# A change to a kernel

A Trainium2 kernel in Tile for eight cores. Each change is traced through the code before it is run; then its result is given, and at the end why.

## The inputs

From the reference program:

~~~python
D_MODEL = 1024
BATCH = 1
SEQ = 1024
DEPTH = 2
N_MIXERS = 2
N_A = (DEPTH + 1) // 2
N_B = DEPTH // 2
N_META = 16
EXPAND = 2
E_CONV = EXPAND * D_MODEL
CONV_WIDTH = 3
E_MLSTM = EXPAND * D_MODEL
N_HEADS = 4
DV = E_MLSTM // N_HEADS
DK = DV // 2
QK = N_HEADS * DK
CHUNK = 64
RMS_EPS = 1e-6
kernel_name = "hybrid_shortconv_mlstm_interleaved"
_drawn_inputs = setup_float32
def setup_float32(seed: int = 0) -> dict:
    key = jax.random.key(0)
    ks = jax.random.split(key, 12)
    f32 = jnp.float32
    x = jax.random.normal(ks[0], (BATCH, SEQ, D_MODEL), f32)
    meta_tokens = jax.random.normal(ks[1], (N_META, D_MODEL), f32)
    norm_w = 1.0 + 0.05 * jax.random.normal(ks[2], (DEPTH, D_MODEL), f32)
    conv_in_w = jax.random.normal(ks[3], (N_A, D_MODEL, 4 * E_CONV), f32) * D_MODEL ** -0.5
    conv_w = jax.random.normal(ks[4], (N_A, CONV_WIDTH, E_CONV), f32) * CONV_WIDTH ** -0.5
    conv_out_w = jax.random.normal(ks[5], (N_A, E_CONV, D_MODEL), f32) * E_CONV ** -0.5
    n_in = 2 * QK + 3 * E_MLSTM + 2 * N_HEADS
    mlstm_in_w = jax.random.normal(ks[6], (N_B, D_MODEL, n_in), f32) * D_MODEL ** -0.5
    i_bias = 0.1 * jax.random.normal(ks[7], (N_B, N_HEADS), f32)
    f_bias = jnp.linspace(3.0, 6.0, N_HEADS, dtype=f32)[None, :] + 0.1 * jax.random.normal(ks[8], (N_B, N_HEADS), f32)
    mlstm_gate_b = jnp.concatenate([i_bias, f_bias], axis=-1)
    mlstm_head_norm_w = 1.0 + 0.05 * jax.random.normal(ks[9], (N_B, E_MLSTM), f32)
    mlstm_out_w = jax.random.normal(ks[10], (N_B, E_MLSTM, D_MODEL), f32) * E_MLSTM ** -0.5
    final_norm_w = 1.0 + 0.05 * jax.random.normal(ks[11], (D_MODEL,), f32)
    return {"x": x, "meta_tokens": meta_tokens, "norm_w": norm_w, "conv_in_w": conv_in_w,
            "conv_w": conv_w, "conv_out_w": conv_out_w, "mlstm_in_w": mlstm_in_w,
            "mlstm_gate_b": mlstm_gate_b, "mlstm_head_norm_w": mlstm_head_norm_w,
            "mlstm_out_w": mlstm_out_w, "final_norm_w": final_norm_w}
def setup_float32(seed=0):
    import zlib
    import numpy as np
    out = dict(_drawn_inputs(seed))
    spreads = {}
    factors = {'mlstm_head_norm_w': 4.128}
    for name, (base, spread) in spreads.items():
        noise = np.random.default_rng([zlib.crc32(name.encode()), seed]).standard_normal(out[name].shape)
        drawn = base * np.exp(spread * noise) if base else spread * noise
        out[name] = __import__('jax').numpy.asarray(drawn.astype(out[name].dtype))
    for name, factor in factors.items():
        out[name] = (out[name] * factor).astype(out[name].dtype)
    return out
def setup_inputs():
    return {k: jnp.asarray(v).astype(jnp.bfloat16) for k, v in setup_float32(0).items()}
~~~

## The kernel

This version passes the check below.

~~~python
from concourse import mybir
import concourse.bass as bass
from concourse.libnrt import PhysicalAddress, TRN2_NUM_CORES_PER_NODE, get_dma_mask_from_physical
from concourse.kernels.custom_comms.subchip_allgather import plan
BF = mybir.dt.bfloat16
F32 = mybir.dt.float32
AF = mybir.ActivationFunctionType
OP = mybir.AluOpType
ENG = mybir.EngineType
GROUPS = [list(range(8))]
EPS = 1e-6
BIG = 1e30
CH1 = [(0, 400, ((16, 0, 0, 384),)), (400, 320, ((0, 3, 0, 256), (256, 5, 0, 64))), (720, 320, ((0, 5, 64, 64), (64, 6, 0, 256)))]
NP = 80
TBLK = [(0, 1), (3, 2), (4, 5), (7, 6)]
def input_shard_spec():
    return {}
def kernel(tc, ins, outs):
    nc = tc.nc
    with (
        tc.manual_schedule(engines={ENG.PE, ENG.SP, ENG.DVE, ENG.Activation}),
        tc.sbuf_pool(name="c", bufs=1) as cp,
        tc.psum_pool(name="ps", bufs=8) as pp,
    ):
        _body(tc, nc, ins, outs[0], cp, pp)
def _body(tc, nc, ins, out, cp, pp):
    x, meta = ins["x"], ins["meta_tokens"]
    v_, s_, g_, t_ = nc.vector, nc.scalar, nc.gpsimd, nc.tensor
    l1_cm = tc.sbuf_pool(name="l1", bufs=1)
    l1 = l1_cm.__enter__()
    w_cm = tc.sbuf_pool(name="w1", bufs=2)
    wp = w_cm.__enter__()
    def ps(name="ps", dtype=F32, n=512, tag="ps"):
        return pp.tile([128, n], dtype, tag=tag, name=name, bufs=6 if tag == "ps" else 2)
    xs = l1.tile([128, 3, 1024], BF, name="xs")
    xw = l1.tile([NP, 1024], BF, name="xw")
    ms = l1.tile([128, 128], BF, name="ms")
    rowsA = l1.tile([16, 128], BF, name="rowsA")
    rowsB = l1.tile([10, 128], BF, name="rowsB")
    mo = l1.tile([2, 1024], BF, name="mo")
    xr = x[0].rearrange("(i p) d -> p i d", p=128)
    nc.sync.dma_start(out=xs[:, 0, :], in_=xr[:, 0, :])
    nc.sync.dma_start(out=ms[:], in_=meta.rearrange("t (c f) -> (t c) f", f=128))
    nc.sync.dma_start(out=xs[:, 1, :], in_=xr[:, 1, :])
    nc.sync.dma_start(out=xs[:, 2, :], in_=xr[:, 2, :])
    nc.sync.dma_start(out=rowsA[:], in_=ins["norm_w"].rearrange("l (k p) -> (l k) p", p=128))
    pid = nc.sync.partition_id()
    par = nc.sync.snap(pid % 2)
    head = nc.sync.snap(pid // 2)
    W1 = l1.tile([128, 8, 4, 256], BF, name="W1")
    ciw = ins["conv_in_w"][0].rearrange("(k p) c -> p k c", p=128)
    def ldw1(g):
        nc.sync.dma_start(out=W1[:, :, g, :], in_=ciw[:, :, bass.ds(g * 2048 + pid * 256, 256)])
    nc.sync.dma_start(out=xw[:], in_=x[0, bass.ds(pid * NP + 384, NP), :])
    nc.sync.dma_start(out=mo[:], in_=meta[bass.ds(pid * 2, 2), :])
    ldw1(1)
    ldw1(2)
    nc.sync.dma_start(
        out=rowsB[0:6, :],
        in_=ins["conv_w"][0, :, bass.ds(pid * 256, 256)].rearrange("j (m p) -> j m p", p=128),
    )
    ldw1(3)
    ldw1(0)
    for hf in range(2):
        nc.sync.dma_start(
            out=rowsB[6 + 2 * hf:8 + 2 * hf, :],
            in_=ins["mlstm_head_norm_w"][0, bass.ds(head * 512 + (par * 256 if hf == 0 else 256 - par * 256), 256)].rearrange("(m p) -> m p", p=128),
        )
    wo1 = l1.tile([128, 16, 1024], BF, name="wo1")
    cow = ins["conv_out_w"][0].rearrange("(k p) d -> p k d", p=128)
    xo = l1.tile([128, 1024], BF, name="xo")
    W2 = cp.tile([128, 8, 1666], BF, name="W2")
    gb = cp.tile([128, 2], BF, name="gb")
    wo2 = cp.tile([128, 4, 1024], BF, name="wo2")
    wfo = cp.tile([128, 128], BF, name="wfo")
    OV, OG, OK, OQ, OO, OZ = 0, 256, 258, 386, 642, 1154
    def late_loads():
        for q in range(4):
            nc.sync.dma_start(out=wo1[:, 4 * q:4 * q + 4, :], in_=cow[:, 4 * q:4 * q + 4, :])
        nc.sync.dma_start(out=xo[:], in_=x[0, bass.ds(pid * 128, 128), :])
        miw = ins["mlstm_in_w"][0].rearrange("(k p) c -> p k c", p=128)
        def ld2(off, n, src):
            nc.sync.dma_start(out=W2[:, :, off:off + n], in_=miw[:, :, bass.ds(src, n)])
        ld2(OK, 128, head * 256 + par * 128 + 1024)
        ld2(OV, 256, head * 512 + par * 256 + 2048)
        ld2(OG, 1, head + 8192)
        ld2(OG + 1, 1, head + 8196)
        ld2(OQ, 128, head * 256 + par * 128)
        ld2(OQ + 128, 128, head * 256 - par * 128 + 128)
        for o, b in ((OO, 4096), (OZ, 6144)):
            ld2(o, 256, head * 512 + par * 256 + b)
            ld2(o + 256, 256, head * 512 - par * 256 + (b + 256))
    def later_loads():
        gbw = ins["mlstm_gate_b"]
        nc.sync.dma_start(out=gb[:, 0:1], in_=gbw[0:1, bass.ds(head, 1)].partition_broadcast(128))
        nc.sync.dma_start(out=gb[:, 1:2], in_=gbw[0:1, bass.ds(head + 4, 1)].partition_broadcast(128))
        mow = ins["mlstm_out_w"][0]
        nc.sync.dma_start(out=wo2[:, 0:2, :], in_=mow[bass.ds(head * 512 + par * 256, 256), :].rearrange("(k p) d -> p k d", p=128))
        nc.sync.dma_start(out=wo2[:, 2:4, :], in_=mow[bass.ds(head * 512 - par * 256 + 256, 256), :].rearrange("(k p) d -> p k d", p=128))
        nc.sync.dma_start(out=wfo[:], in_=ins["final_norm_w"].rearrange("(o d) -> o d", o=1)[:, bass.ds(pid * 128, 128)].partition_broadcast(128))
    onesb = cp.tile([128, 512], BF, name="onesb")
    mhalf = cp.tile([128, 4], F32, name="mhalf")
    ss = cp.tile([128, 20], F32, name="ss")
    rst = cp.tile([128, 9], F32, name="rst")
    B8 = cp.tile([128, 128], F32, name="B8")
    tiny = cp.tile([128, 1], F32, name="tiny")
    idf = cp.tile([128, 128], F32, name="idf")
    idb = cp.tile([128, 128], BF, name="idb")
    cols = cp.tile([128, 40], F32, name="cols")
    nw0, nw1 = cols[:, 0:8], cols[:, 8:16]
    cw = lambda j, m: cols[:, 16 + 2 * j + m:17 + 2 * j + m]
    hw = lambda ch: cols[:, 22 + ch:23 + ch]
    moT = cp.tile([128, 16], F32, name="moT")
    uT = l1.tile([128, 8, 400], BF, name="uT")
    up = l1.tile([128, 8, NP], BF, name="up")
    uR = l1.tile([128, 8, 8, NP], BF, name="uR")
    onesf = cp.tile([128, 128], F32, name="onesf")
    pc = l1.tile([128, 2, 1042], F32, name="pc")
    def sumsq(src, c, mid, w=1024, n=128):
        scr = wp.tile([128, 1024], BF, tag="scr", name="scr")
        if mid > 0:
            v_.scalar_tensor_tensor(out=scr[0:n, 0:mid], in0=src[:, 0:mid], scalar=1.0 / 1024, in1=src[:, 0:mid], op0=OP.mult, op1=OP.mult, accum_out=ss[0:n, c:c + 1])
        if mid < w:
            scr = wp.tile([128, 1024], BF, tag="scr2", name="scr2", bufs=1)
            s_.activation(out=scr[0:n, mid:w], in_=src[:, mid:w], func=AF.Square, scale=1.0 / 32, accum_out=ss[0:n, 10 + c:11 + c])
    def comb(c):
        v_.scalar_tensor_tensor(out=rst[:, c:c + 1], in0=ss[:, c:c + 1], scalar=EPS, in1=ss[:, 10 + c:11 + c], op0=OP.add, op1=OP.add)
    def pw(lo, hi):
        g_.tensor_tensor(out=rst[:, lo:hi], in0=rst[:, lo:hi], in1=mhalf[:, 0:hi - lo], op=OP.pow)
    def scale(src, c, n=128):
        v_.tensor_scalar(out=src, in0=src, scalar1=rst[0:n, c:c + 1], scalar2=None, op0=OP.mult)
    def evac(pt_, w, ks, eng):
        for j, k in enumerate(ks):
            dst = uT[:, k, 16:16 + w]
            if eng == 0:
                s_.activation(out=dst, in_=pt_[:, w * j:w * j + w], func=AF.Copy, scale=nw0[:, k:k + 1])
            else:
                v_.tensor_scalar(out=dst, in0=pt_[:, w * j:w * j + w], scalar1=nw0[:, k:k + 1], scalar2=None, op0=OP.mult)
    v_.memset(onesb[:], 1.0)
    v_.memset(mhalf[:], -0.5)
    v_.memset(ss[:], 0.0)
    v_.memset(onesf[:], 1.0)
    v_.memset(pc[:, :, 0:2], 0.0)
    vpid = nc.vector.partition_id()
    vpar = nc.vector.snap(vpid % 2)
    gpid = nc.gpsimd.partition_id()
    gpar = nc.gpsimd.snap(gpid % 2)
    s_.activation(out=tiny[:], in_=mhalf[:, 0:1], func=AF.Silu)
    wps = ps("warm", tag="tp")
    warm = lambda n: [t_.matmul(wps[:], lhsT=onesb[:, 0:128], rhs=onesb[:], start=True, stop=True, skip_group_check=True) for _ in range(n)]
    warm(12)
    g_.memset(idf[:], 0.0)
    g_.affine_select(out=idf[:], in_=idf[:], compare_op=OP.not_equal, fill=1.0, base=0,
                     pattern=[[-1, 128]], channel_multiplier=1)
    g_.memset(B8[:], 1.0)
    b8v = B8[:].rearrange("p (a b) -> p a b", b=8)
    g_.affine_select(out=b8v, in_=b8v, compare_op=OP.is_ge, fill=0.0, base=0, pattern=[[-8, 16], [0, 8]], channel_multiplier=1)
    g_.affine_select(out=b8v, in_=b8v, compare_op=OP.is_ge, fill=0.0, base=7, pattern=[[8, 16], [0, 8]], channel_multiplier=-1)
    v_.tensor_copy(out=idb[:], in_=idf[:])
    sumsq(xs[:, 0, :], 0, 512)
    sumsq(ms[:], 2, 128, 128)
    comb(0)
    pw(0, 1)
    sumsq(xs[:, 1, :], 1, 384)
    comb(1)
    pw(1, 2)
    sumsq(xs[:, 2, :], 3, 512)
    scale(xs[:, 0, :], 0)
    comb(3)
    pw(3, 4)
    pts = [ps("ptr", BF, 1024) for _ in range(4)]
    def tr(i):
        for k in range(8):
            t_.transpose(pts[k // 2][:, 384 * (k % 2) + 128 * i:384 * (k % 2) + 128 * i + 128], xs[:, i, 128 * k:128 * k + 128], idb[:])
    tr(0)
    msp = ps("msp", tag="tp")
    t_.matmul(msp[:, 0:1], lhsT=B8[:], rhs=ss[:, 2:3], start=True, stop=True, skip_group_check=True)
    cpt = ps("cpt", BF, 1024)
    t_.transpose(cpt[:, 0:16], rowsA[:, :], idb[0:16, 0:16])
    sumsq(xw[:], 4, 0, n=NP)
    scale(xs[:, 1, :], 1)
    tr(1)
    v_.tensor_copy(out=cols[:, 0:16], in_=cpt[:, 0:16])
    v_.tensor_scalar(out=rst[:, 2:3], in0=msp[:, 0:1], scalar1=EPS, scalar2=None, op0=OP.add)
    pw(2, 3)
    scale(xs[:, 2, :], 3)
    tr(2)
    evac(pts[0], 384, (0, 1), 1)
    evac(pts[1], 384, (2, 3), 0)
    scale(ms[:], 2)
    pm = ps("pm", BF, 1024)
    t_.transpose(pm[:, 0:128], ms[:], idb[:])
    evac(pts[2], 384, (4, 5), 1)
    v_.tensor_tensor(out=uT[:, :, 0:16], in0=pm[:, 0:128].rearrange("p (t c) -> p c t", c=8),
                     in1=nw0.unsqueeze(2).to_broadcast([128, 8, 16]), op=OP.mult)
    evac(pts[3], 384, (6, 7), 0)
    comb(4)
    pw(4, 5)
    def own_piece():
        scale(xw[:], 4, NP)
        pt_ = ps("ptr", BF, 1024, tag="tp")
        for k in range(8):
            t_.transpose(pt_[:, NP * k:NP * k + NP], xw[:, 128 * k:128 * k + 128], idb[0:NP, 0:NP])
        v_.tensor_tensor(out=up[:], in0=pt_[:, 0:8 * NP].rearrange("p (k t) -> p k t", t=NP),
                         in1=nw0.unsqueeze(2).to_broadcast([128, 8, NP]), op=OP.mult)
        v_.tensor_copy(out=wo1[:, 0, 0:1], in_=up[:, 7, NP - 1:NP])
        cc.remote_dma_broadcast_einops(uR[:], up[:], remote_sem=cc.sems[2], repeat="R p k t -> S p R k t")
        late_loads()
    gs = l1.tile([128, 2, 8, 130], BF, name="gs")
    gg = l1.tile([128, 2, 8, 130], BF, name="gg")
    U = cp.tile([128, 128], F32, name="U")
    sel = cp.tile([16, 4, 128], F32, name="sel")
    selc = cp.tile([16, 4], F32, name="selc")
    mk = cp.tile([128, 2, 4, 128], F32, name="mk")
    tri = cp.tile([128, 128], F32, name="tri")
    pt = cp.tile([128, 2], F32, name="pt")
    sp = cp.tile([128, 2], F32, name="sp")
    spn = cp.tile([128, 2], F32, name="spn")
    tt = cp.tile([16, 4], F32, name="tt")
    ri = cp.tile([16, 1], F32, name="ri")
    def const_a():
        g_.affine_select(out=U[:], in_=onesf[:], compare_op=OP.is_ge, fill=0.0, base=0,
                         pattern=[[1, 128]], channel_multiplier=-1)
        g_.iota(ri[:], pattern=[[0, 1]], base=0, channel_multiplier=1, allow_small_or_imprecise_dtypes=True)
        v_.memset(pt[:, 0:1], 0.0)
        v_.memset(pt[:, 1:2], 1.0)
        v_.tensor_scalar(out=tri[:], in0=U[:], scalar1=BIG, scalar2=-BIG, op0=OP.mult, op1=OP.add)
        v_.tensor_copy(out=sp[:, 0:1], in_=pt[:, bass.ds(vpar, 1)])
        v_.tensor_scalar(out=sp[:, 1:2], in0=sp[:, 0:1], scalar1=-1.0, scalar2=1.0, op0=OP.mult, op1=OP.add)
        v_.tensor_scalar(out=spn[:], in0=sp[:], scalar1=-BIG, scalar2=None, op0=OP.mult)
    def const_b(par_):
        for i in (0, 1):
            a, b = (sp[:, 1 - i:2 - i], sp[:, i:i + 1])
            nb = spn[:, 1 - i:2 - i]
            if par_ == 0:
                v_.tensor_scalar(out=mk[:, 0, i, :], in0=tri[:], scalar1=a, scalar2=None, op0=OP.mult)
                v_.tensor_scalar(out=mk[:, 1, i, :], in0=tri[:], scalar1=b, scalar2=nb, op0=OP.mult, op1=OP.add)
            else:
                v_.tensor_copy(out=mk[:, :, 2 + i, :], in_=mk[:, :, i, :])
    def const_c():
        for i, (t0, t1) in enumerate(TBLK):
            v_.tensor_scalar(out=tt[:, i:i + 1], in0=sp[0:16, 0:1], scalar1=float(t1 - t0), scalar2=float(1 + t0), op0=OP.mult, op1=OP.add)
        v_.tensor_scalar(out=selc[:], in0=tt[:], scalar1=ri[:, 0:1], scalar2=None, op0=OP.is_equal)
        v_.tensor_copy(out=sel[:], in_=selc[:].unsqueeze(2).to_broadcast([16, 4, 128]))
    def p1_mm(m, c, g):
        (c0, n, _) = CH1[c]
        a = ps(f"p1_{g}")
        late = (m, c, g) == (0, 0, 1)
        for k in range(8):
            rhs = uR[:, 4 * c - 4:4 * c, k, :] if c > 0 else uT[:, k, 16:400] if late else uT[:, k, :]
            t_.matmul(a[:, 16 if late else 0:n], lhsT=W1[:, k, g, 128 * m:128 * m + 128], rhs=rhs, start=k == 0, stop=k == 7, skip_group_check=late)
        for k in range(8 if late else 0):
            t_.matmul(a[:, 0:16], lhsT=W1[:, k, g, 128 * m:128 * m + 128], rhs=uT[:, k, 0:16], start=False, stop=k == 7, skip_group_check=True)
        return a
    with tc.collective(replica_groups=GROUPS, shared_outs=[gg[:], uR[:]], sems=3) as cc:
        def stage(m, c, hooks={}):
            (c0, n, segs) = CH1[c]
            hook = lambda g: [f() for f in hooks.get(g, ())]
            a1 = p1_mm(m, c, 1)
            csb = wp.tile([128, 400], F32, tag="csb", name="csb")
            s_.activation(out=csb[:, 0:n], in_=a1[:, 0:n], func=AF.Copy)
            hook(1)
            a2 = p1_mm(m, c, 2)
            v_.tensor_tensor(out=pc[:, m, 2 + c0:2 + c0 + n], in0=a2[:, 0:n], in1=csb[:, 0:n], op=OP.mult)
            if m == 0 and c == 0:
                cpt2 = ps("cpt2", BF, 1024, tag="tp")
                t_.transpose(cpt2[:, 0:6], rowsB[0:6, :], idb[0:6, 0:6])
                v_.tensor_copy(out=cols[:, 16:22], in_=cpt2[:, 0:6])
            y = wp.tile([128, 400], F32, tag="y", name="y")
            v_.tensor_scalar(out=y[:, 0:n], in0=pc[:, m, c0:c0 + n], scalar1=cw(0, m), scalar2=None, op0=OP.mult)
            v_.scalar_tensor_tensor(out=y[:, 0:n], in0=pc[:, m, c0 + 1:c0 + 1 + n], scalar=cw(1, m), in1=y[:, 0:n], op0=OP.mult, op1=OP.add)
            v_.scalar_tensor_tensor(out=y[:, 0:n], in0=pc[:, m, c0 + 2:c0 + 2 + n], scalar=cw(2, m), in1=y[:, 0:n], op0=OP.mult, op1=OP.add)
            hook(2)
            a3 = p1_mm(m, c, 3)
            sz = wp.tile([128, 400], F32, tag="sz", name="sz")
            s_.activation(out=sz[:, 0:n], in_=a3[:, 0:n], func=AF.Silu)
            v_.tensor_tensor(out=y[:, 0:n], in0=y[:, 0:n], in1=sz[:, 0:n], op=OP.mult)
            hook(3)
            a0 = p1_mm(m, c, 0)
            if c0 == 0:
                v_.tensor_tensor(out=gs[:, m, :, 128:130], in0=a0[:, 0:16].rearrange("p (s j) -> p s j", j=2),
                                 in1=y[:, 0:16].rearrange("p (s j) -> p s j", j=2), op=OP.mult)
            for o, b, cb, w in segs:
                if w >= 128:
                    v_.tensor_tensor(out=gs[:, m, b:b + w // 128, 0:128], in0=a0[:, o:o + w].rearrange("p (s j) -> p s j", j=128),
                                     in1=y[:, o:o + w].rearrange("p (s j) -> p s j", j=128), op=OP.mult)
                else:
                    v_.tensor_tensor(out=gs[:, m, b, cb:cb + w], in0=a0[:, o:o + w], in1=y[:, o:o + w], op=OP.mult)
            hook(0)
        def exchange(m):
            inc = cc.remote_dma_broadcast_einops(gg[:, m], gs[:, m], remote_sem=cc.sems[m], rearrange="R p S f -> S p R f")
            cc.wait_inc(cc.sems[m], inc, acquire=[gg[:, m]])
        def head_norm_cols():
            pmo = ps("pmo", BF, 1024, tag="tp")
            for k in range(8):
                t_.transpose(pmo[:, 2 * k:2 * k + 2], mo[:, 128 * k:128 * k + 128], idb[0:2, 0:2])
            v_.tensor_copy(out=moT[:], in_=pmo[:, 0:16])
            cpt3 = ps("cpt3", BF, 1024, tag="tp")
            t_.transpose(cpt3[:, 0:10], rowsB[:, :], idb[0:10, 0:10])
            v_.tensor_copy(out=cols[:, 22:26], in_=cpt3[:, 6:10])
        stage(0, 0, {1: (own_piece,)})
        stage(1, 0, {3: (const_a,)})
        cc.wait_inc(cc.sems[2], 16, acquire=[uR[:]])
        stage(0, 1, {3: (lambda: const_b(0),)})
        stage(0, 2, {3: (head_norm_cols,)})
        exchange(0)
        stage(1, 1, {3: (lambda: const_b(1),)})
        stage(1, 2, {1: (const_c,)})
        v_.tensor_copy(out=wo2[:, 0, 0:1], in_=gs[:, 1, 7, 127:128])
        v_.tensor_copy(out=gb[:, 0:1], in_=gs[:, 1, 7, 127:128])
        exchange(1)
        later_loads()
    for k in range(8):
        v_.tensor_scalar(out=W2[:, k, :], in0=W2[:, k, :], scalar1=nw1[:, k:k + 1], scalar2=None, op0=OP.mult)
    s_.activation(out=tiny[:], in_=mhalf[:, 0:1], func=AF.Exp)
    hT = cp.tile([128, 8, 130], BF, name="hT")
    u2 = cp.tile([128, 8, 8, 130], BF, name="u2")
    rbc = cp.tile([128, 8, 132], F32, name="rbc")
    rown = cp.tile([128, 132], F32, name="rown")
    kT = cp.tile([128, 2, 8, 130], BF, name="kT")
    vs = cp.tile([128, 2, 9, 256], BF, name="vs")
    v_.memset(vs[:, 0, 0, :], 0.0)
    rc = cp.tile([128, 2], F32, name="rc")
    dg1 = cp.tile([128, 130], F32, name="dg1")
    v_.memset(rc[:], 1.0)
    v_.memset(rown[:], 0.0)
    banks = [(0, 1), (2, 3, 4), (5, 6, 7)]
    acc = [ps(f"o1_{b}") for b in range(3)]
    sm1 = ps("sm1", tag="tp")
    for b, mm in enumerate(banks):
        for j, m in enumerate(mm):
            a = acc[b][:, 130 * j:130 * j + 130]
            for R in range(8):
                t_.matmul(a, lhsT=wo1[:, 2 * R, 128 * m:128 * m + 128], rhs=gg[:, 0, R, :],
                          start=(R == 0 and j == 0), stop=False, skip_group_check=True)
            t_.matmul(a[:, 0:128], lhsT=xo[:, 128 * m:128 * m + 128], rhs=idb[:], start=False, stop=False, skip_group_check=True)
    with tc.collective(replica_groups=GROUPS, shared_outs=[u2[:], rbc[:], kT[:, 1], vs[:, 1]], sems=10) as cc:
        sqs, sqt = {}, {}
        for b, mm in enumerate(banks):
            for j, m in enumerate(mm):
                a = acc[b][:, 130 * j:130 * j + 130]
                for R in range(8):
                    t_.matmul(a, lhsT=wo1[:, 2 * R + 1, 128 * m:128 * m + 128], rhs=gg[:, 1, R, :],
                              start=False, stop=R == 7, skip_group_check=True)
            w = 130 * len(mm)
            nm = len(mm)
            hb = hT[:, mm[0]:mm[-1] + 1, :]
            ab = acc[b][:, 0:w].rearrange("p (m t) -> p m t", t=130)
            v_.tensor_copy(out=hb[:, :, 0:128], in_=ab[:, :, 0:128])
            v_.tensor_tensor(out=hb[:, :, 128:130], in0=ab[:, :, 128:130], in1=moT[:, 2 * mm[0]:2 * mm[0] + 2 * nm].rearrange("p (m j) -> p m j", j=2), op=OP.add)
            for m in mm:
                inc = cc.remote_dma_broadcast_einops(u2[:, m], hT[:, m], remote_sem=cc.sems[m], repeat="R p f -> S p R f")
            sq = l1.tile([128, 3, 130], F32, name=f"sq{b}")
            sqt[b] = sq
            s_.activation(out=sq[:, 0:nm, :], in_=hb, func=AF.Square)
        for b, mm in enumerate(banks):
            nm = len(mm)
            sq = sqt[b]
            sqs[b] = cp.tile([128, 130], F32, name=f"sqs{b}")
            v_.tensor_reduce(out=sqs[b][:], in_=sq[:, 0:nm, :].rearrange("p m t -> p t m"), axis=mybir.AxisListType.X, op=OP.add)
            if b == 1:
                v_.tensor_tensor(out=sqs[1][:], in0=sqs[0][:], in1=sqs[1][:], op=OP.add)
            if b == 2:
                sqb = cp.tile([128, 130], BF, name="sqb")
                v_.tensor_tensor(out=sqb[:], in0=sqs[1][:], in1=sqs[2][:], op=OP.add)
        wo_cm = w_cm
        w_cm.__exit__(None, None, None)
        l1_cm.__exit__(None, None, None)
        l2_cm = tc.sbuf_pool(name="l2", bufs=1, reuse_waits="tile")
        l2 = l2_cm.__enter__()
        w_cm = tc.sbuf_pool(name="w2", bufs=2, reuse_waits="tile")
        wp = w_cm.__enter__()
        KC = ((0, 3), (3, 3), (6, 2))
        pk = [ps(f"pk{j}") for j in range(3)]
        pv = {T: ps(f"pv{T}", tag="tp" if T == 3 else "ps") for T in (1, 2, 3)}
        for k in range(8):
            cc.wait_inc(cc.sems[k], 16, acquire=[u2[:, k]])
            for j, (s0, sn) in enumerate(KC):
                t_.matmul(pk[j][:, 0:sn * 130], lhsT=W2[:, k, OK:OK + 128], rhs=u2[:, k, s0:s0 + sn, :], start=k == 0, stop=k == 7)
            for T in (1, 2, 3):
                t_.matmul(pv[T][:, 0:258], lhsT=u2[:, k, T - 1, 0:128], rhs=W2[:, k, OV:OV + 258], start=k == 0, stop=k == 7)
            if k == 4:
                t_.matmul(sm1[:, 0:1], lhsT=sqb[:, 0:128], rhs=onesb[:, 0:1], start=True, stop=True, skip_group_check=True)
                t_.matmul(sm1[0:2, 1:2], lhsT=sqb[:, 128:130], rhs=onesb[:, 0:1], start=True, stop=True, skip_group_check=True)
                v_.tensor_scalar(out=rc[:, 0:1], in0=sm1[:, 0:1], scalar1=1.0 / 1024, scalar2=EPS, op0=OP.mult, op1=OP.add)
                v_.tensor_scalar(out=rc[0:2, 1:2], in0=sm1[0:2, 1:2], scalar1=1.0 / 1024, scalar2=EPS, op0=OP.mult, op1=OP.add)
                g_.tensor_tensor(out=rc[:], in0=rc[:], in1=mhalf[:, 0:2], op=OP.pow)
                v_.tensor_scalar(out=dg1[:, 0:128], in0=idf[:], scalar1=rc[:, 0:1], scalar2=None, op0=OP.mult)
                v_.tensor_scalar(out=dg1[:, 128:130], in0=idf[:, 0:2], scalar1=rc[:, 1:2], scalar2=None, op0=OP.mult)
                v_.tensor_copy(out=rown[:, 130:131], in_=rc[:, 0:1])
            if k == 6:
                rps = sm1[:, 8:138]
                t_.matmul(rps, lhsT=onesf[:], rhs=dg1[:], start=True, stop=True, skip_group_check=True)
                v_.tensor_copy(out=rown[:, 0:130], in_=rps)
                inc = cc.remote_dma_broadcast_einops(rbc[:], rown[:], remote_sem=cc.sems[8], repeat="R p f -> S p R f")
        gp = cp.tile([128, 2, 9], F32, name="gp")
        v_.memset(gp[:], 0.0)
        rt = cp.tile([128, 3, 9], F32, name="rt")
        v_.memset(rt[:], 1.0)
        rinv = cp.tile([128, 9], BF, name="rinv")
        kTm = l2.tile([128, 2, 16], BF, name="kTm")
        for j, (s0, sn) in enumerate(KC):
            v_.tensor_copy(out=kT[:, 0, s0:s0 + sn, :], in_=pk[j][:, 0:sn * 130].rearrange("p (s t) -> p s t", t=130))
        def v_out(T):
            s_.activation(out=vs[:, 0, T, :], in_=pv[T][:, 0:256], func=AF.Copy)
            v_.tensor_copy(out=gp[:, :, T], in_=pv[T][:, 256:258])
        for T in (1, 2, 3):
            v_out(T)
        u2m = l2.tile([128, 8, 16], BF, name="u2m")
        def token_scales():
            cc.wait_inc(cc.sems[8], 16, acquire=[rbc[:]])
            v_.tensor_tensor(out=u2m[:].rearrange("p k (s j) -> p k s j", j=2), in0=u2[:, :, :, 128:130],
                             in1=rbc[:, :, 128:130].unsqueeze(1).to_broadcast([128, 8, 8, 2]), op=OP.mult)
            v_.tensor_copy(out=rt[:, 0, 1:9], in_=rbc[:, :, 130])
            v_.tensor_tensor(out=rt[:, 1, :], in0=rt[:, 0, :], in1=rt[:, 0, :], op=OP.mult)
            v_.reciprocal(out=rt[:, 2, :], in_=rt[:, 0, :])
            v_.tensor_copy(out=rinv[:], in_=rt[:, 2, :])
        u2o = l2.tile([128, 8, 4, 128], BF, name="u2o")
        def own_tokens(i, e=v_, par_=vpar):
            t0, t1 = TBLK[i]
            tb = e.snap(par_ * (t1 - t0) + t0)
            e.tensor_tensor(out=u2o[:, :, i, :], in0=u2[:, :, bass.ds(tb, 1), 0:128].rearrange("p k o t -> p k (o t)"),
                             in1=rbc[:, bass.ds(tb, 1), 0:128].to_broadcast([128, 8, 128]), op=OP.mult)
        for T in (4, 5, 6, 7, 8):
            pv[T] = ps(f"pv{T}")
            for k in range(8):
                t_.matmul(pv[T][:, 0:258], lhsT=u2[:, k, T - 1, 0:128], rhs=W2[:, k, OV:OV + 258], start=k == 0, stop=k == 7)
            v_out(T)
            if T == 5:
                token_scales()
                own_tokens(3, g_, gpar)
                own_tokens(0)
        pv0 = ps("pv0")
        for k in range(8):
            t_.matmul(pv0[0:16, 0:258], lhsT=u2m[:, k, :], rhs=W2[:, k, OV:OV + 258], start=k == 0, stop=k == 7)
        s_.activation(out=vs[0:16, 0, 0, :], in_=pv0[0:16, 0:256], func=AF.Copy)
        v_.tensor_copy(out=gp[0:16, :, 0], in_=pv0[0:16, 256:258])
        same = plan(2, 0) == plan(2, 1)
        nbits = set()
        for arm in tc.SwitchCoreId([ENG.Pool], n=TRN2_NUM_CORES_PER_NODE if same else 4 * TRN2_NUM_CORES_PER_NODE):
            me = plan(2, arm.node_id_4 & 1)[arm.pa.phys]
            w = me.writes[1 - me.rank]
            pa = PhysicalAddress.from_phys(w.dst)
            full = get_dma_mask_from_physical(me.phys, w.dst)
            nbits.add(bin(full).count("1"))
            for dst, src in ((kT[:, 1], kT[:, 0]), (vs[:, 1], vs[:, 0])):
                cc.remote_dma(out_ap=dst, in_ap=src, remote_sem=cc.sems[9], pid=pa.pnc, routing_id=pa.rid, dma_engine_mask=full)
        assert len(nbits) == 1, nbits
        cc.wait_inc(cc.sems[9], 2 * nbits.pop(), acquire=[kT[:, 1], vs[:, 1]])
    qT = l2.tile([128, 2, 512], BF, name="qT")
    def queries(b):
        pq = ps("pq")
        for k in range(8):
            t_.matmul(pq[:], lhsT=W2[:, k, OQ + 128 * b:OQ + 128 * b + 128], rhs=u2o[:, k].rearrange("p s t -> p (s t)"),
                      start=k == 0, stop=k == 7)
        s_.activation(out=qT[:, b, :], in_=pq[:], func=AF.Copy, scale=1.0 / 16)
    hres = l2.tile([128, 8, 128], BF, name="hres")
    og = l2.tile([128, 4, 512], F32, name="og")
    zo = {}
    def gate_mm(i, nm, mid=None, at=3, post=True, bs=(0, 1, 2, 3)):
        off = {"z": OZ, "o": OO}[nm]
        pz = ps("pz") if bs[0] == 0 else zo[i, nm]
        zo[i, nm] = pz
        for b in bs:
            if b == at and mid is not None:
                mid()
            for k in range(8):
                t_.matmul(pz[:, 128 * b:128 * b + 128], lhsT=W2[:, k, off + 128 * b:off + 128 * b + 128], rhs=u2o[:, k, i, :],
                          start=(b == 0 and k == 0), stop=k == 7, skip_group_check=True)
        if post:
            gate_post(i, nm)
    def gate_post(i, nm):
        pz = zo[i, nm]
        th = wp.tile([128, 512], F32, tag=nm + "h", name=nm + "h")
        s_.activation(out=th[:], in_=pz[:], func=AF.Tanh, scale=0.5)
        if nm == "z":
            v_.scalar_tensor_tensor(out=og[:, i, :], in0=th[:], scalar=1.0, in1=pz[:], op0=OP.add, op1=OP.mult)
        else:
            v_.scalar_tensor_tensor(out=og[:, i, :], in0=th[:], scalar=1.0, in1=og[:, i, :], op0=OP.add, op1=OP.mult)
    ig, lf = cp.tile([128, 9], F32, name="ig"), cp.tile([128, 9], F32, name="lf")
    gbf = cp.tile([128, 2], F32, name="gbf")
    v_.tensor_copy(out=gbf[:], in_=gb[:])
    v_.tensor_tensor(out=gp[:], in0=gp[:], in1=rt[:, 0, :].unsqueeze(1).to_broadcast([128, 2, 9]), op=OP.mult)
    v_.tensor_scalar(out=ig[:], in0=gp[:, 0, :], scalar1=gbf[:, 0:1], scalar2=None, op0=OP.add)
    fg, fa = cp.tile([128, 9], F32, name="fg"), cp.tile([128, 9], F32, name="fa")
    v_.tensor_scalar(out=fg[:], in0=gp[:, 1, :], scalar1=gbf[:, 1:2], scalar2=None, op0=OP.add)
    own_tokens(1)
    s_.activation(out=fa[:], in_=fg[:], func=AF.Abs)
    s_.activation(out=fa[:], in_=fa[:], func=AF.Exp, scale=-1.0)
    s_.activation(out=fa[:], in_=fa[:], func=AF.Ln, bias=1.0)
    s_.activation(out=tiny[:], in_=mhalf[:, 0:1], func=AF.Exp)
    v_.memset(lf[:], 0.0)
    v_.scalar_tensor_tensor(out=lf[:, 1:9], in0=fg[:, 1:9], scalar=0.0, in1=fa[:, 1:9], op0=OP.min, op1=OP.subtract)
    v_.scalar_tensor_tensor(out=lf[0:16, 0:1], in0=fg[0:16, 0:1], scalar=0.0, in1=fa[0:16, 0:1], op0=OP.min, op1=OP.subtract)
    gate_mm(0, "z", post=False)
    gate_mm(0, "o", post=False)
    fp = ps("fp", tag="tp")
    t_.matmul(fp[:, 0:9], lhsT=U[:], rhs=lf[:], start=True, stop=True, skip_group_check=True)
    t_.matmul(fp[:, 16:25], lhsT=onesf[:], rhs=lf[:], start=True, stop=True, skip_group_check=True)
    tot, car, F, A = (cp.tile([128, 9], F32, name=nm) for nm in ("tot", "car", "F", "A"))
    v_.tensor_copy(out=tot[:], in_=fp[:, 16:25])
    v_.tensor_tensor_scan(out=car[:], data0=onesf[:, 0:9], data1=tot[:], initial=0.0, op0=OP.mult, op1=OP.add)
    v_.tensor_tensor(out=car[:], in0=car[:], in1=tot[:], op=OP.subtract)
    v_.tensor_tensor(out=F[:], in0=fp[:, 0:9], in1=car[:], op=OP.add)
    v_.memset(A[:, 0:1], -BIG)
    v_.tensor_tensor(out=A[:, 1:9], in0=ig[:, 1:9], in1=F[:, 1:9], op=OP.subtract)
    v_.tensor_tensor(out=A[0:16, 0:1], in0=ig[0:16, 0:1], in1=F[0:16, 0:1], op=OP.subtract)
    own_tokens(2)
    MF = cp.tile([9, 2, 128], F32, name="MF")
    AT = cp.tile([9, 128], F32, name="AT")
    def running_max():
        tp = ps("tp", tag="tp")
        t_.transpose(tp[0:9, 0:128], A[:], idf[:])
        t_.transpose(tp[0:9, 128:256], F[:], idf[:])
        v_.tensor_copy(out=AT[:], in_=tp[0:9, 0:128])
        v_.tensor_tensor_scan(out=MF[:, 0, :], data0=AT[:], data1=AT[:], initial=-BIG, op0=OP.max, op1=OP.max)
        v_.tensor_copy(out=MF[:, 1, :], in_=tp[0:9, 128:256])
    gate_mm(1, "z", running_max, 3, False)
    t1 = ps("t1", tag="tp")
    t_.transpose(t1[0:1, 0:9], MF[:, 0, 127:128], idf[0:9, 0:9])
    ex = cp.tile([1, 10], F32, name="ex")
    exi = cp.tile([1, 9], F32, name="exi")
    v_.tensor_copy(out=exi[:], in_=t1[0:1, 0:9])
    v_.memset(ex[:, 0:1], 0.0)
    v_.tensor_tensor_scan(out=ex[:, 1:10], data0=exi[:], data1=exi[:], initial=0.0, op0=OP.max, op1=OP.max)
    gate_post(0, "z")
    queries(0)
    exc = cp.tile([9, 1], F32, name="exc")
    t2 = ps("t2", tag="tp")
    t_.transpose(t2[0:9, 0:1], ex[:, 0:9], idf[0:1, 0:1])
    v_.tensor_copy(out=exc[:], in_=t2[0:9, 0:1])
    v_.tensor_scalar(out=MF[:, 0, :], in0=MF[:, 0, :], scalar1=exc[:, 0:1], scalar2=-1.0, op0=OP.max, op1=OP.mult)
    v_.tensor_tensor(out=MF[:, 1, :], in0=MF[:, 0, :], in1=MF[:, 1, :], op=OP.subtract)
    gate_post(0, "o")
    gate_post(1, "z")
    queries(1)
    v_.tensor_tensor(out=kTm[:].rearrange("p b (s j) -> p b s j", j=2), in0=kT[:, :, :, 128:130],
                     in1=rbc[:, :, 128:130].unsqueeze(1).to_broadcast([128, 2, 8, 2]), op=OP.mult)
    bm, em_ps = ps("bm", tag="tp"), ps("em_ps", tag="tp")
    for i in range(4):
        t_.matmul(bm[:, 128 * i:128 * i + 128], lhsT=sel[0:9, i, :], rhs=MF[:, 0, :], start=True, stop=True, skip_group_check=True)
    t_.matmul(em_ps[:, 0:4], lhsT=MF[:, 1, :], rhs=selc[0:9, :], start=True, stop=True, skip_group_check=True)
    nM = l2.tile([128, 3, 4, 128], F32, name="nM")
    emm = l2.tile([128, 4], F32, name="emm")
    s_.activation(out=nM[:, 2], in_=bm[:].rearrange("p (s t) -> p s t", t=128), func=AF.Copy)
    s_.activation(out=emm[:], in_=em_ps[:, 0:4], func=AF.Exp)
    gate_mm(1, "o", post=False)
    def mask_add(i):
        v_.tensor_tensor(out=nM[:, 0:2, i, :], in0=mk[:, :, i, :], in1=nM[:, 2, i, :].unsqueeze(1).to_broadcast([128, 2, 128]), op=OP.add)
    Pt = l2.tile([128, 9, 512], BF, name="Pt")
    nMf = nM[:, 2].rearrange("p s t -> p (s t)")
    gn = l2.tile([128, 4, 512], BF, name="gn")
    pq2 = l2.tile([128, 4, 1024], BF, name="pq2")
    ax = l2.tile([128, 4, 10, 128], BF, name="ax")
    fo = l2.tile([128, 4, 2, 65], F32, name="fo")
    fx = l2.tile([128, 3, 8, 2, 65], F32, name="fx")
    fx3 = l2.tile([128, 2, 9, 65], F32, name="fx3")
    def scores(J):
        n = 16 if J == 0 else 128
        c0 = 0 if J == 0 else 128 * ((J - 1) // 2)
        S = ps("S")
        Dt = wp.tile([128, 512], F32, tag="Dt", name="Dt")
        for b in range(2):
            lt = kTm[:, b, :] if J == 0 else kT[:, b, J - 1, 0:128]
            t_.matmul(S[0:n, c0:512], lhsT=lt, rhs=qT[:, b, c0:512], start=b == 0, stop=b == 1)
        if J == 0:
            s_.activation(out=Dt[0:n, :], in_=nMf[0:n, :], func=AF.Exp, bias=A[0:n, 0:1])
        else:
            i = (J - 1) // 2
            s_.activation(out=Dt[:, c0:c0 + 128], in_=nM[:, (J - 1) % 2, i, :], func=AF.Exp, bias=A[:, J:J + 1])
            if c0 + 128 < 512:
                s_.activation(out=Dt[:, c0 + 128:512], in_=nMf[:, c0 + 128:512], func=AF.Exp, bias=A[:, J:J + 1])
        v_.scalar_tensor_tensor(out=Pt[0:n, J, c0:512], in0=S[0:n, c0:512], scalar=rt[0:n, 1, J:J + 1], in1=Dt[0:n, c0:512], op0=OP.mult, op1=OP.mult)
    st = {}
    def num_mm(i):
        last = 2 * i + 2
        sm = ps("sm", tag="tp")
        xm = wp.tile([128, 4], F32, tag="xm", name="xm")
        sqn = wp.tile([128, 512], BF, tag="sqn", name="sqn")
        for h, bs in enumerate(((0, 1, 2, 3),) if i < 3 else ((0, 1), (2, 3))):
            num = ps("num")
            lo, hi = 128 * bs[0], 128 * bs[-1] + 128
            for J in range(last + 1):
                n = 16 if J == 0 else 128
                p_ = Pt[0:n, J, 128 * i:128 * i + 128]
                for b in bs:
                    t_.matmul(num[:, 128 * b - lo:128 * b - lo + 128], lhsT=vs[0:n, b // 2, J, 128 * (b % 2):128 * (b % 2) + 128], rhs=p_,
                              start=(J == 0 and b == bs[0]), stop=J == last, skip_group_check=True)
                if h == 0:
                    t_.matmul(sm[:, 0:1], lhsT=p_, rhs=rinv[0:n, J:J + 1], start=J == 0, stop=J == last, skip_group_check=True)
            v_.tensor_tensor(out=gn[:, i, lo:hi], in0=num[:, 0:hi - lo], in1=og[:, i, lo:hi], op=OP.mult)
            s_.activation(out=sqn[:, lo:hi], in_=num[:, 0:hi - lo], func=AF.Square)
            if h == 0:
                v_.tensor_scalar(out=xm[:, 0:1], in0=sm[:, 0:1], scalar1=-1.0, scalar2=emm[:, i:i + 1], op0=OP.mult, op1=OP.max)
                v_.tensor_tensor(out=xm[:, 1:2], in0=sm[:, 0:1], in1=xm[:, 0:1], op=OP.max)
                v_.scalar_tensor_tensor(out=xm[:, 2:3], in0=xm[:, 1:2], scalar=EPS, in1=xm[:, 1:2], op0=OP.mult, op1=OP.mult)
        st[i] = (sm, sqn, xm)
    def ssq2_mm(i):
        sm, sqn, xm = st[i]
        for b in range(4):
            t_.matmul(sm[:, 1:2], lhsT=sqn[:, 128 * b:128 * b + 128], rhs=onesb[:, 0:1], start=False, stop=b == 3, skip_group_check=True)
        v_.scalar_tensor_tensor(out=xm[:, 3:4], in0=sm[:, 1:2], scalar=1.0 / 512, in1=xm[:, 2:3], op0=OP.mult, op1=OP.add)
        g_.tensor_tensor(out=xm[:, 3:4], in0=xm[:, 3:4], in1=mhalf[:, 0:1], op=OP.pow)
    def part_mm(i, mid=None, at=(0, 2)):
        xm = st[i][2]
        c = xm[:, 3:4]
        cuts = ((0, 512), (512, 1024)) if i < 3 else ((0, 512), (512, 768), (768, 1024))
        def out_part(j, lo, hi, po):
            if j == 1:
                v_.tensor_scalar(out=pq2[:, i, lo:hi], in0=po[:, 0:hi - lo], scalar1=c, scalar2=None, op0=OP.mult)
            else:
                s_.activation(out=pq2[:, i, lo:hi], in_=po[:, 0:hi - lo], func=AF.Copy, scale=c)
        first = None
        for j, (lo, hi) in enumerate(cuts):
            po = ps("part")
            for b in range(4):
                if mid is not None and (j, b) == at:
                    mid()
                    if j == 1:
                        out_part(*first)
                t_.matmul(po[:, 0:hi - lo], lhsT=gn[:, i, 128 * b:128 * b + 128], rhs=wo2[:, b, lo:hi], start=b == 0, stop=b == 3)
            if j == 0 and at[0] == 1:
                first = (j, lo, hi, po)
            else:
                out_part(j, lo, hi, po)
        cc.remote_dma_broadcast_einops(ax[:, i, 0:8], pq2[:, i].rearrange("p (s f) -> p s f", f=128), remote_sem=cc.sems[2 * i],
                                       rearrange="R p S f -> S p R f")
    def sum_v(i):
        cc.wait_inc(cc.sems[2 * i], 16, acquire=[ax[:, i, 0:8]])
        sv = wp.tile([128, 2, 128], F32, tag="sv", name="sv")
        v_.tensor_reduce(out=sv[:], in_=ax[:, i].rearrange("p (h r) f -> p r f h", r=2), axis=mybir.AxisListType.X, op=OP.add)
        v_.tensor_tensor(out=fo[:, i, :, 0:64].bitcast(BF), in0=sv[:], in1=wfo[:].unsqueeze(1).to_broadcast([128, 2, 128]), op=OP.mult)
        for pr in range(2):
            scr = wp.tile([128, 128], BF, tag="scrf", name="scrf")
            s_.activation(out=scr[:], in_=sv[:, pr], func=AF.Square, scale=1.0 / 32, accum_out=fo[:, i, pr, 64:65])
        cc.remote_dma_broadcast_einops(fx[:, i], fo[:, i], remote_sem=cc.sems[2 * i + 1], repeat="R p b f -> S p R b f")
    def sum_mm(i):
        cc.wait_inc(cc.sems[2 * i], 16, acquire=[ax[:, i, 0:8]])
        for pr in range(2):
            a = ps("po")[:, 0:128]
            t_.matmul(a, lhsT=hres[:, TBLK[i][pr], :], rhs=idb[:], start=True, stop=False)
            for h in range(4):
                t_.matmul(a, lhsT=idb[:], rhs=ax[:, i, 2 * h + pr, :], start=False, stop=h == 3)
            piece(i, pr, a)
            if i == 3:
                cc.remote_dma_broadcast_einops(fx3[:, pr, 0:8], fo[:, 3, pr], remote_sem=cc.sems[7 + pr], repeat="R p f -> S p R f")
        if i < 3:
            cc.remote_dma_broadcast_einops(fx[:, i], fo[:, i], remote_sem=cc.sems[2 * i + 1], repeat="R p b f -> S p R b f")
    def piece(i, pr, a):
        v_.tensor_tensor(out=fo[:, i, pr, 0:64].bitcast(BF), in0=a, in1=wfo[:], op=OP.mult)
        scr = wp.tile([128, 128], BF, tag="scrf", name="scrf")
        s_.activation(out=scr[:], in_=a, func=AF.Square, scale=1.0 / 32, accum_out=fo[:, i, pr, 64:65])
    def finish_a(i, prs, sss):
        n = len(prs)
        fs = wp.tile([128, 2], F32, tag="fs", name="fs", bufs=4)
        v_.tensor_reduce(out=fs[:, 0:n], in_=sss, axis=mybir.AxisListType.X, op=OP.add)
        if i < 3:
            v_.tensor_scalar(out=fs[:, 0:n], in0=fs[:, 0:n], scalar1=EPS, scalar2=None, op0=OP.add)
        g_.tensor_tensor(out=fs[:, 0:n], in0=fs[:, 0:n], in1=mhalf[:, 0:n], op=OP.pow)
        return fs
    def finish_b(i, prs, srcs, fs):
        for j, pr in enumerate(prs):
            T = TBLK[i][pr]
            r = fs[:, j:j + 1]
            ob = wp.tile([128, 8, 128], BF, tag="ob", name="ob", bufs=4)
            if True:
                cuts = ((0, 8),) if (i, pr) != (3, 1) else ((0, 4), (4, 8))
                for lo, hi in cuts:
                    v_.tensor_scalar(out=ob[:, lo:hi], in0=srcs[j][:, lo:hi], scalar1=r, scalar2=None, op0=OP.mult)
                    if len(cuts) > 1:
                        nc.sync.dma_start(out=out[0, 128 * T:128 * T + 128, 128 * lo:128 * hi], in_=ob[:, lo:hi].rearrange("p r d -> p (r d)"))
                if len(cuts) > 1:
                    continue
            nc.sync.dma_start(out=out[0, 128 * T:128 * T + 128, :], in_=ob[:].rearrange("p r d -> p (r d)"))
    fss = {}
    def fin_a(i):
        cc.wait_inc(cc.sems[2 * i + 1], 16, acquire=[fx[:, i]])
        fss[i] = finish_a(i, (0, 1), fx[:, i, :, :, 64].rearrange("p r j -> p j r"))
    def fin_b(i):
        finish_b(i, (0, 1), [fx[:, i, :, pr, 0:64].bitcast(BF) for pr in range(2)], fss[i])
    with tc.collective(replica_groups=GROUPS, shared_outs=[ax[:, :, 0:8], fx[:], fx3[:, :, 0:8]], sems=9) as cc:
        v_.memset(fx3[:, :, 8, :], EPS)
        mask_add(0)
        for J in (0, 1, 2):
            scores(J)
        gate_post(1, "o")
        for ch in range(4):
            v_.tensor_scalar(out=wo2[:, ch, :], in0=wo2[:, ch, :], scalar1=hw(ch), scalar2=0.25, op0=OP.mult, op1=OP.mult)
        gate_mm(2, "z")
        num_mm(0)
        v_.tensor_copy(out=hres[:], in_=u2[:, bass.ds(vpid, 1), :, 0:128].rearrange("p o s t -> p (o s) t"))
        mask_add(1)
        scores(3)
        scores(4)
        hrt = ps("hrt", BF, 1024, tag="tp")
        for j, T in enumerate(TBLK[0] + TBLK[1]):
            t_.transpose(hrt[:, 128 * j:128 * j + 128], hres[:, T, :], idb[:])
        s_.activation(out=ax[:, 0:2, 8:10, :], in_=hrt[:, 0:512].rearrange("p (s r f) -> p s r f", s=2, r=2), func=AF.Copy)
        gate_mm(2, "o", lambda: ssq2_mm(0))
        part_mm(0)
        num_mm(1)
        mask_add(2)
        scores(5)
        scores(6)
        gate_mm(3, "z", lambda: ssq2_mm(1))
        part_mm(1)
        sum_v(0)
        num_mm(2)
        mask_add(3)
        scores(7)
        scores(8)
        gate_mm(3, "o", post=False, bs=(0, 1))
        sum_v(1)
        fin_a(0)
        part_mm(2, lambda: ssq2_mm(2))
        fin_b(0)
        gate_mm(3, "o", bs=(2, 3))
        fin_a(1)
        num_mm(3)
        sum_mm(2)
        part_mm(3, lambda: ssq2_mm(3), (0, 2))
        fin_b(1)
        fin_a(2)
        sum_mm(3)
        fin_b(2)
        fs3 = []
        for pr in range(2):
            cc.wait_inc(cc.sems[7 + pr], 16, acquire=[fx3[:, pr, 0:8]])
            fs3.append(finish_a(3, (pr,), fx3[:, pr, :, 64].unsqueeze(1)))
        for pr in range(2):
            finish_b(3, (pr,), [fx3[:, pr, 0:8, 0:64].bitcast(BF)], fs3[pr])
    w_cm.__exit__(None, None, None)
    l2_cm.__exit__(None, None, None)
~~~

## The check

Each version is built for the chip and then run in the instruction-level simulator with its race detector on. The run must end, and the outputs must be finite and agree with the reference within bounds. A version can fail by a data race, a semaphore race, a deadlock, NaN or inf, wrong values, a read of memory that it has not written, or a refusal by the build. The simulator fills memory that was never written with NaN and refuses most reads of bytes that still belong to an earlier tile. Tile gives a tile its slot at its first write; tiles of one tag take their slots in the order in which the code first writes them, while other ready work may be reordered; a deadlock over slots is found when the kernel is built. The race detector takes semaphore waits and drains, with what follows from them, as order. Queue order serves between TensorE's matmuls and transposes, except in the row-tile case below; on another engine it does not order a compute instruction's write after an earlier compute instruction's read, whatever the distance. It also counts as data races, when nothing orders them, two engines on one PSUM bank and 32-partition quadrant, reads included; two matmuls from different row tiles of one tiling mode into one bank and quadrant; and two Pool instructions in which different Q7 cores both read or both write the same 16 partitions, the cores being counted from each operand's start partition. A wait on an engine's compute instruction covers its earlier compute instructions. Most reads of SBUF or PSUM bytes last written under another tensor's name are refused, padding included.

## Change 1, to the kernel above

~~~diff
--- before.py
+++ after.py
@@ -172,30 +172,31 @@
     def tr(i):
         for k in range(8):
             t_.transpose(pts[k // 2][:, 384 * (k % 2) + 128 * i:384 * (k % 2) + 128 * i + 128], xs[:, i, 128 * k:128 * k + 128], idb[:])
-    tr(0)
     msp = ps("msp", tag="tp")
     t_.matmul(msp[:, 0:1], lhsT=B8[:], rhs=ss[:, 2:3], start=True, stop=True, skip_group_check=True)
     cpt = ps("cpt", BF, 1024)
     t_.transpose(cpt[:, 0:16], rowsA[:, :], idb[0:16, 0:16])
+    tr(0)
     sumsq(xw[:], 4, 0, n=NP)
     scale(xs[:, 1, :], 1)
     tr(1)
+    scale(xs[:, 2, :], 3)
     v_.tensor_copy(out=cols[:, 0:16], in_=cpt[:, 0:16])
     v_.tensor_scalar(out=rst[:, 2:3], in0=msp[:, 0:1], scalar1=EPS, scalar2=None, op0=OP.add)
     pw(2, 3)
-    scale(xs[:, 2, :], 3)
     tr(2)
     evac(pts[0], 384, (0, 1), 1)
     evac(pts[1], 384, (2, 3), 0)
     scale(ms[:], 2)
-    pm = ps("pm", BF, 1024)
-    t_.transpose(pm[:, 0:128], ms[:], idb[:])
     evac(pts[2], 384, (4, 5), 1)
-    v_.tensor_tensor(out=uT[:, :, 0:16], in0=pm[:, 0:128].rearrange("p (t c) -> p c t", c=8),
-                     in1=nw0.unsqueeze(2).to_broadcast([128, 8, 16]), op=OP.mult)
     evac(pts[3], 384, (6, 7), 0)
     comb(4)
     pw(4, 5)
+    def meta_cols():
+        pm = ps("pm", BF, 1024)
+        t_.transpose(pm[:, 0:128], ms[:], idb[:])
+        v_.tensor_tensor(out=uT[:, :, 0:16], in0=pm[:, 0:128].rearrange("p (t c) -> p c t", c=8),
+                         in1=nw0.unsqueeze(2).to_broadcast([128, 8, 16]), op=OP.mult)
     def own_piece():
         scale(xw[:], 4, NP)
         pt_ = ps("ptr", BF, 1024, tag="tp")
@@ -249,6 +250,8 @@
         for k in range(8):
             rhs = uR[:, 4 * c - 4:4 * c, k, :] if c > 0 else uT[:, k, 16:400] if late else uT[:, k, :]
             t_.matmul(a[:, 16 if late else 0:n], lhsT=W1[:, k, g, 128 * m:128 * m + 128], rhs=rhs, start=k == 0, stop=k == 7, skip_group_check=late)
+        if late:
+            meta_cols()
         for k in range(8 if late else 0):
             t_.matmul(a[:, 0:16], lhsT=W1[:, k, g, 128 * m:128 * m + 128], rhs=uT[:, k, 0:16], start=False, stop=k == 7, skip_group_check=True)
         return a
@@ -505,7 +508,6 @@
     v_.memset(A[:, 0:1], -BIG)
     v_.tensor_tensor(out=A[:, 1:9], in0=ig[:, 1:9], in1=F[:, 1:9], op=OP.subtract)
     v_.tensor_tensor(out=A[0:16, 0:1], in0=ig[0:16, 0:1], in1=F[0:16, 0:1], op=OP.subtract)
-    own_tokens(2)
     MF = cp.tile([9, 2, 128], F32, name="MF")
     AT = cp.tile([9, 128], F32, name="AT")
     def running_max():
@@ -532,6 +534,7 @@
     v_.tensor_scalar(out=MF[:, 0, :], in0=MF[:, 0, :], scalar1=exc[:, 0:1], scalar2=-1.0, op0=OP.max, op1=OP.mult)
     v_.tensor_tensor(out=MF[:, 1, :], in0=MF[:, 0, :], in1=MF[:, 1, :], op=OP.subtract)
     gate_post(0, "o")
+    own_tokens(2)
     gate_post(1, "z")
     queries(1)
     v_.tensor_tensor(out=kTm[:].rearrange("p b (s j) -> p b s j", j=2), in0=kT[:, :, :, 128:130],
@@ -692,12 +695,12 @@
         mask_add(1)
         scores(3)
         scores(4)
+        gate_mm(2, "o", lambda: ssq2_mm(0))
+        part_mm(0)
         hrt = ps("hrt", BF, 1024, tag="tp")
         for j, T in enumerate(TBLK[0] + TBLK[1]):
             t_.transpose(hrt[:, 128 * j:128 * j + 128], hres[:, T, :], idb[:])
         s_.activation(out=ax[:, 0:2, 8:10, :], in_=hrt[:, 0:512].rearrange("p (s r f) -> p s r f", s=2, r=2), func=AF.Copy)
-        gate_mm(2, "o", lambda: ssq2_mm(0))
-        part_mm(0)
         num_mm(1)
         mask_add(2)
         scores(5)
~~~

### Trace

1. The diff, hunk by hunk.
 - Prologue: `msp` (tag tp) and `cpt` (tag ps) are written before `tr(0)`. `scale(xs[:, 2, :], 3)` comes before the `cols` copy. The `pm` transpose and the `uT[:, :, 0:16]` write go into `meta_cols()`.
 - `p1_mm`: `meta_cols()` is called between the two late matmul loops.
 - After `A`: `own_tokens(2)` is removed; it wrote `u2o[:, :, 2, :]` from `u2` and `rbc`.
 - After `gate_post(0, "o")`: `own_tokens(2)` is added.
 - Last collective: `hrt` (tag tp), its four transposes and the `ax[:, 0:2, 8:10, :]` write now follow `gate_mm(2, "o", ...)` and `part_mm(0)`.

2. Can the earlier `msp` and `cpt` block PE? `msp` needs `B8` from Pool and `ss[:, 2:3]` from `sumsq(ms[:], 2, 128, 128)`, where mid equals w, so only DVE writes it. `cpt` needs the `rowsA` DMA and `idb`. None of these waits for `tr(0)`. On tag ps the first writes now run cpt, pts[0..3], making five of six banks. On tag tp they remain wps, then msp. No cycle arises.

3. Is the scale of `xs[:, 2, :]` ready earlier? `comb(3)` and `pw(3, 4)` still precede it, and `tr(2)` still follows it. `rst[:, 2:3]` is a different column. The `cols` copy still precedes `evac`, which reads `nw0`. This move is sound.

4. Does `meta_cols()` spoil the open sum? In the late call, k=0 with start writes `a[:, 16:400]` and clears that bank's bits. Columns 0:16 therefore have clear bits; the second loop overwrites at k=0 and adds for k=1 to 7. Between them `pm` is transposed. The Trainium skill's PSUM page says a 2-byte transpose clears the bits of its bank. `a` is live as the sixth ps tile, so `pm` takes a released one, such as cpt's or a pts bank whose evac reads are already issued. `a` stays untouched.

5. Who supplies the inputs of `meta_cols`? `scale(ms[:], 2)` stands earlier on DVE. The first late loop reads `uT[:, k, 16:400]`, written by the evacs; the second reads `uT[:, k, 0:16]`, written by the DVE product of `pm` and `nw0`. That product is issued before `own_piece` and depends only on `ms`, `pm` and `cols`. PE reaches the second loop after the transpose, so no cycle closes. Calls with g = 2, 3, 0 read all 400 columns afterwards.

6. Who writes `u2o` before each reader? The tile is `[128, 8, 4, 128]`. `own_tokens(3, g_, gpar)` and `own_tokens(0)` run after T == 5, giving blocks 3 and 0. `own_tokens(1)` gives block 1 before the `fa` activations. Block 2 came from the removed call. Gate readers: `gate_mm(0, ...)` reads block 0 and `gate_mm(1, "z", running_max, 3, False)` reads block 1, both fine. `gate_mm(2, "z")` is much later.

7. Do the queries also read only one block? They do not: `rhs=u2o[:, k].rearrange("p s t -> p (s t)")` takes all 512 columns, s = 0 to 3. Block 2 is columns 256:384. The new order is `gate_post(0, "z")`, `queries(0)`, the `exc`/`t2`/`MF` lines, `gate_post(0, "o")`, `own_tokens(2)`, `gate_post(1, "z")`, `queries(1)`. At `queries(0)`, k=0, the columns 256:384 have no writer under the name `u2o`; k=3 and k=7 are the same.

8. Could scheduling put the write first? Dependencies follow traced order, so the later DVE write becomes a write after `queries(0)`'s read and waits for it. That makes the order definite rather than racing. `queries(1)` reads all four blocks written, but `qT[:, 0, 256:384]` already came from missing data.

9. What do those bytes hold? `l2` is opened after `l1_cm` and `w_cm` exit, and `u2o` follows only the small `kTm` and `u2m`, so its 8 KiB per partition lies over freed `l1` space near `xs` and `xw`. The bytes are an earlier tile's; had they never been written they would be NaN.

10. Is the `hrt` move safe? `hres` is copied from `u2` before it. `ax` slots 8:10 are first read in `sum_v(0)`, still after the ACT write. On tag tp, `hrt` comes after `sm` of block 0, whose last reader in `ssq2_mm(0)` now precedes it, and before `num_mm(1)`'s `sm`. Two slots suffice.

11. The prologue, the late matmuls and `hrt` close. The fault met on every schedule is the first PE read of `u2o` block 2 in `queries(0)`, ahead of its only writer. The forecast is a refused read of another tile's data, before any NaN could spread to an output.

Verdict before the run: it reads memory that it has not written, or goes out of bounds (chance of passing: 2 in 100).

### Result

The version read memory that it had not written, or went out of bounds.

~~~text
concourse.bass_interp.WorkerFailure: Worker process crashed during simulation: 1 (exit code 1), 2 (exit code 1), 3 (exit code 1), 4 (exit code 1), 5 (exit code 1), 6 (exit code 1), 7 (exit code 1), 8 (exit code 1)
Worker 1 raised RuntimeError: Attempt to read data for sbuf tensor u2o_933 (id: 92) accessed memory that's potentially conflicting with
- xs_108 (line 35, id: 6)
(The other workers' errors are in this exception's `raised`, and on stderr.)
~~~

## Trying a fix

Step 7 found it, and step 9 the bytes: `u2o_933` (id 92) is the tile whose block 2 `queries(0)` reads unwritten, and `xs_108` (line 35, id 6) the earlier owner. The moved `own_tokens(2)` must precede `queries(0)`; directly before it still keeps `running_max` ahead.

~~~diff
--- before.py
+++ after.py
@@ -527,4 +527,5 @@
     v_.tensor_tensor_scan(out=ex[:, 1:10], data0=exi[:], data1=exi[:], initial=0.0, op0=OP.max, op1=OP.max)
     gate_post(0, "z")
+    own_tokens(2)
     queries(0)
     exc = cp.tile([9, 1], F32, name="exc")
@@ -535,5 +536,4 @@
     v_.tensor_tensor(out=MF[:, 1, :], in0=MF[:, 0, :], in1=MF[:, 1, :], op=OP.subtract)
     gate_post(0, "o")
-    own_tokens(2)
     gate_post(1, "z")
     queries(1)
~~~

All four blocks of `u2o` are now written before `queries(0)` reads 512 columns. The product needs only `u2` and `rbc`, both acquired earlier, so PE waiting on DVE there closes no cycle: the transpose into `t1` is already issued and `t2` comes later. No tile is added. The remaining risk is a second fault in the moved `meta_cols` or `hrt`, which the early stop may have hidden; their slots and orders appear sound. Chance of passing: 90 in 100.

The patched version passed the check.

The run confirms that block 2 written ahead of `queries(0)` cures the refused read; the patched version was not run on a chip. The call still comes later than in the original, behind `running_max`, but gives up its place behind the `MF` lines. Moving `queries(0)` behind `own_tokens(2)` would keep that place; no run tried it. The prologue, `meta_cols` and `hrt` hunks passed together, so none is proven alone.

## Why change 1 failed

Most readers of a whole tile, such as the matmuls of `queries(0)`, need every block of it written earlier, in traced order, under that tile's name. The refusal of an earlier tile's bytes is the check's stated rule; the order comes from the code. Before the change `own_tokens(2)`, standing right after the writes of `A`, protected `queries(0)`. By the code a chip would be harmed too: `qT[:, 0, 256:384]` would come from leftover bytes and enter the scores (not run).

The trace in hindsight. The forecast was right. Step 7 decided it, by setting the 512-column operand of `queries(0)` against the new place of `own_tokens(2)`. Step 8 holds and made the order definite, and step 9 holds in choosing an earlier tile's bytes over unwritten ones. Recounted, `u2o` takes 8 × 4 × 128 × 2 = 8192 bytes per partition; `kTm` and `u2m`, which the code creates before it in `l2`, take 64 and 256, and `xs` takes 6144; the overlap that the check reported fits.

The patched version passes with the moved `msp`, `cpt`, `meta_cols()` and `hrt` untouched by the repair, so the doubts raised in steps 2 to 5 and 10 are settled for the check, not for a chip.

To carry over. When a call that fills one block of a tile is moved later, look for readers that flatten the whole tile, such as `rearrange("p s t -> p (s t)")`, as well as those that index the block, and confirm that the fill still precedes the first of them.
